# A change to a kernel

A Trainium2 kernel in Tile for eight cores. Each change is traced through the code before it is run; then its result is given, and at the end why.

## The inputs

From the reference program:

~~~python
D_MODEL = 1024
BATCH = 1
SEQ = 256
DEPTH = 2
N_META = 16
N_MIXERS = 2
POOL_WINDOWS = (2, 4, 8, 16)
N_POOL_GROUPS = len(POOL_WINDOWS)
POOL_GROUP = D_MODEL // N_POOL_GROUPS
DIFF_HEAD_DIM = 64
DIFF_HEADS = D_MODEL // (2 * DIFF_HEAD_DIM)
D_FF = 256 * ((8 * D_MODEL // 3 + 255) // 256)
Q_BLOCK = 128
EPS = 1e-6
N_POOL_LAYERS = (DEPTH + 1) // 2
N_ATTN_LAYERS = DEPTH // 2
kernel_name = 'hybrid_pool_diffattn_macaron'
_drawn_inputs = setup_float32
def setup_float32(seed: int = 0) -> dict:
    key = jax.random.key(0)
    ks = jax.random.split(key, 20)
    f32 = jnp.float32
    nrm = lambda k, s, sc: jax.random.normal(k, s, f32) * sc
    gain = lambda k, s: 1.0 + 0.02 * jax.random.normal(k, s, f32)
    NP, NA = N_POOL_LAYERS, N_ATTN_LAYERS
    return {
        'x': jax.random.normal(ks[0], (BATCH, SEQ, D_MODEL), f32),
        'meta_tokens': nrm(ks[1], (N_META, D_MODEL), 1.0),
        'ffn_norm_pre': gain(ks[2], (DEPTH, 2, D_MODEL)),
        'ffn_norm_post': gain(ks[3], (DEPTH, 2, D_MODEL)),
        'ffn_w1': nrm(ks[4], (DEPTH, 2, D_MODEL, D_FF), D_MODEL ** -0.5),
        'ffn_w3': nrm(ks[5], (DEPTH, 2, D_MODEL, D_FF), D_MODEL ** -0.5),
        'ffn_w2': nrm(ks[6], (DEPTH, 2, D_FF, D_MODEL), D_FF ** -0.5),
        'mix_norm_pre': gain(ks[7], (DEPTH, D_MODEL)),
        'mix_norm_post': gain(ks[8], (DEPTH, D_MODEL)),
        'pool_w': nrm(ks[9], (NP, N_POOL_GROUPS, POOL_GROUP, POOL_GROUP), POOL_GROUP ** -0.5),
        'pool_b': nrm(ks[10], (NP, N_POOL_GROUPS, POOL_GROUP), 0.01),
        'pool_scale': 1.0 + 0.1 * jax.random.normal(ks[11], (NP, D_MODEL), f32),
        'attn_w_qkv': nrm(ks[12], (NA, D_MODEL, 3 * D_MODEL), D_MODEL ** -0.5),
        'attn_w_o': nrm(ks[13], (NA, D_MODEL, D_MODEL), D_MODEL ** -0.5),
        'attn_lambda_q1': nrm(ks[14], (NA, DIFF_HEAD_DIM), 0.1),
        'attn_lambda_k1': nrm(ks[15], (NA, DIFF_HEAD_DIM), 0.1),
        'attn_lambda_q2': nrm(ks[16], (NA, DIFF_HEAD_DIM), 0.1),
        'attn_lambda_k2': nrm(ks[17], (NA, DIFF_HEAD_DIM), 0.1),
        'attn_subln': gain(ks[18], (NA, 2 * DIFF_HEAD_DIM)),
    }
def setup_float32(seed=0):
    import zlib
    import numpy as np
    out = dict(_drawn_inputs(seed))
    spreads = {}
    factors = {'ffn_norm_post': 3.119,
     'attn_lambda_q1': 200.0,
     'attn_subln': 200.0,
     'mix_norm_pre': 3.01,
     'mix_norm_post': 3.499}
    for name, (base, spread) in spreads.items():
        noise = np.random.default_rng([zlib.crc32(name.encode()), seed]).standard_normal(out[name].shape)
        drawn = base * np.exp(spread * noise) if base else spread * noise
        out[name] = __import__('jax').numpy.asarray(drawn.astype(out[name].dtype))
    for name, factor in factors.items():
        out[name] = (out[name] * factor).astype(out[name].dtype)
    return out
def setup_inputs():
    return {k: jnp.asarray(v).astype(jnp.bfloat16) for k, v in setup_float32(0).items()}
~~~

## The kernel

This version passes the check below. Lines that stand in the diff are not repeated here, as marked.

~~~python
import math
import concourse.bass as bass
from concourse import mybir
BF = mybir.dt.bfloat16
FP = mybir.dt.float32
HF = mybir.dt.float16
I32 = mybir.dt.int32
ALU = mybir.AluOpType
ACTF = mybir.ActivationFunctionType
AX = mybir.AxisListType
D = 1024
FF = 352
MT = (128, 128, 96)
EPS = 1e-6
HALO = 15
W_OF = (18, 16)
T0_OF = (0, 144)
LAM_INIT = 0.8 - 0.6 * math.exp(-0.3)
PRE, POST, MPRE, MPOST, PB, PS, SUB = 0, 32, 64, 80, 96, 104, 112
WINS = (2, 4, 8, 16)
def input_shard_spec():
    c8 = ("core_a", "core_b", "hbm")
    return {
        "ffn_w1": (None, None, None, c8),
        "ffn_w3": (None, None, None, c8),
        "ffn_w2": (None, None, c8, None),
        "attn_w_o": (None, c8, None),
    }
def kernel(tc, ins, outs):
    nc = tc.nc
    G8 = [list(range(8))]
    out = outs[0]
    nc.scalar.preload_act_table_set("natural_log_exp_and_others")
    with tc.sbuf_pool(name="cst", bufs=1) as cst, tc.sbuf_pool(
        name="wts", bufs=1
    ) as wts, tc.sbuf_pool(name="xch", bufs=1) as xch, tc.sbuf_pool(
        name="wrk", bufs=2
    ) as wrk, tc.psum_pool(name="ps", bufs=2) as ps, tc.tile_pool(
        name="dr", bufs=1, space=bass.MemoryType.DRAM
    ) as dr:
        x0 = wts.tile([128, D], BF, name="x0")
        x1 = wts.tile([128, D], BF, name="x1")
        xm = wts.tile([16, D], BF, name="xm")
        nc.sync.dma_start(out=x0[:], in_=ins["x"][0, 0:128, :])
        nc.scalar.dma_start(out=xm[:], in_=ins["meta_tokens"][:, :])
        vec = wts.tile([113, 128], BF, name="vec")
        nc.scalar.dma_start(out=vec[0:32, :], in_=ins["ffn_norm_pre"].rearrange("a b (t p) -> (a b t) p", p=128))
        nc.scalar.dma_start(out=vec[32:64, :], in_=ins["ffn_norm_post"].rearrange("a b (t p) -> (a b t) p", p=128))
        nc.scalar.dma_start(out=vec[64:80, :], in_=ins["mix_norm_pre"].rearrange("a (t p) -> (a t) p", p=128))
        nc.scalar.dma_start(out=vec[80:96, :], in_=ins["mix_norm_post"].rearrange("a (t p) -> (a t) p", p=128))
        nc.scalar.dma_start(out=vec[96:104, :], in_=ins["pool_b"].rearrange("a g (t p) -> (a g t) p", p=128))
        nc.scalar.dma_start(out=vec[104:112, :], in_=ins["pool_scale"].rearrange("a (t p) -> (a t) p", p=128))
        nc.scalar.dma_start(out=vec[112:113, :], in_=ins["attn_subln"][:, :])
        nc.scalar.dma_start(out=x1[:], in_=ins["x"][0, 128:256, :])
        pbr = wts.tile([1, D], BF, name="pbr")
        nc.scalar.dma_start(out=pbr[:], in_=ins["pool_b"].rearrange("a g p -> a (g p)"))
        lamv = wts.tile([1, 4, 64], BF, name="lamv")
        for i, nm in enumerate(("q1", "k1", "q2", "k2")):
            nc.scalar.dma_start(out=lamv[:, i, :], in_=ins["attn_lambda_" + nm][:, :])
# ... lines 60 to 68 stand in the diff
            for wt, st in ((w1, s1), (w3, s3)):
                for k in range(0, 8, 2):
                    pending.append((wt[:, k : k + 2, :], st[:, k : k + 2, :]))
            for m, ms in enumerate(MT):
                pending.append((w2[0:ms, m, :], s2[m * 128 : m * 128 + ms, :]))
            W1[i, j], W3[i, j], W2[i, j] = w1, w3, w2
        def pump(after=None, n=1):
            for _ in range(n):
                if not pending:
                    return
                o, i = pending.pop(0)
                d = nc.sync.dma_start(out=o, in_=i)
                if after is not None:
                    tc.add_manual_dep(d.ins, after.ins.name, mybir.DependencyInfo(mybir.DependencyClass.Sync, mybir.DependencyReason.DATA), reason="load pacing")
        load_ffn(0, 0)
        pump(n=11)
        pw = wts.tile([128, 8, 256], BF, name="pw")
        pending.append((pw[:], ins["pool_w"][0].rearrange("g (c p) d -> p (g c) d", p=128)))
        load_ffn(0, 1)
        load_ffn(1, 0)
        wqkv = wts.tile([128, 8, 3, 128], BF, name="wqkv")
        pid_s = nc.sync.partition_id()
        sq = ins["attn_w_qkv"][0].rearrange("(k p) f -> p k f", p=128)
        for n in range(3):
            for k in (0, 4):
                pending.append((wqkv[:, k : k + 4, n, :], sq[:, k : k + 4, bass.ds(pid_s * 128 + n * 1024, 128)]))
        wo = wts.tile([128, D], BF, name="wo")
        pending.append((wo[:], ins["attn_w_o"][0]))
        load_ffn(1, 1)
        o1024 = cst.tile([128, 128], BF, name="o1024")
        nc.vector.memset(o1024[:], 1.0 / 1024)
        ones_f = cst.tile([128, 296], FP, name="ones_f")
        nc.vector.memset(ones_f[:], 1.0)
        idf = cst.tile([128, 128], FP, name="idf")
        nc.gpsimd.affine_select(out=idf[:], in_=ones_f[:, 0:128], pattern=[[-1, 128]], compare_op=ALU.is_equal, fill=0.0, base=0, channel_multiplier=1)
        id_h = cst.tile([128, 128], HF, name="id_h")
        nc.vector.tensor_copy(id_h[:], idf[:])
        id_b = cst.tile([128, 128], BF, name="id_b")
        nc.vector.tensor_copy(id_b[:], idf[:])
        band = cst.tile([128, 296], BF, name="band")
# ... lines 109 to 115 stand in the diff
        nc.vector.memset(zer[:], 0.0)
        tri = cst.tile([128, 64], FP, name="tri")
        for c in range(2):
            s = slice(c * 64, c * 64 + 64)
            nc.gpsimd.affine_select(out=tri[s, :], in_=zer[s, :], pattern=[[-1, 64]], compare_op=ALU.is_ge, fill=-1e30, base=0, channel_multiplier=1)
        stk = cst.tile([128, 64], FP, name="stk")
        nc.vector.tensor_add(stk[:], idf[:, 0:64], idf[:, 64:128])
        iot = cst.tile([128, 144], FP, name="iot")
        nc.gpsimd.iota(iot[:], pattern=[[1, 144]], base=1, channel_multiplier=0, allow_small_or_imprecise_dtypes=True)
        pid = nc.vector.partition_id()
        sel = {}
        for nm, g, base in (("am", 0, 0), ("a0", 0, 16), ("b0", 1, 16), ("b1", 1, 144)):
            w = W_OF[g] + HALO
            K = T0_OF[g] - HALO - base
            t = cst.tile([128, w], BF, name="sel_" + nm)
            nc.vector.tensor_copy(t[:], band[:, bass.ds(pid * W_OF[g] + (31 + K), w)])
            sel[nm] = t
        cntA = cst.tile([128, 18], FP, name="cntA")
        nc.vector.tensor_copy(cntA[:], iot[:, bass.ds(pid * 18, 18)])
        invA = cst.tile([128, 4, 18], FP, name="invA")
        for i, w in enumerate(WINS):
            nc.vector.tensor_scalar(invA[:, i, :], cntA[:], float(w), None, ALU.min)
        nc.vector.reciprocal(invA[:], invA[:])
        vps = ps.tile([128, 113], BF, name="vps", tag="S", bufs=1)
        nc.tensor.transpose(vps[:], vec[:], id_b[0:113, 0:113])
        gv = cst.tile([128, 113], FP, name="gv")
        nc.vector.tensor_copy(gv[:], vps[:])
        nc.vector.tensor_scalar(gv[:, 32:64], gv[:, 32:64], 0.5, None, ALU.mult)
        nc.vector.tensor_scalar(gv[:, 112:113], gv[:, 112:113], 1.0 - LAM_INIT, None, ALU.mult)
        psg = cst.tile([128, 8], FP, name="psg")
        nc.vector.tensor_mul(psg[:], gv[:, PS : PS + 8], gv[:, MPOST : MPOST + 8])
        oneb = cst.tile([1, 32], BF, name="oneb")
        nc.vector.memset(oneb[:], 1.0)
        epst = cst.tile([128, 1], FP, name="epst")
        nc.vector.memset(epst[:], EPS)
        def gb(col, w):
            return gv[:, col : col + 8].unsqueeze(2).to_broadcast([128, 8, w])
        lp = cst.tile([1, 2, 64], FP, name="lp")
        nc.vector.tensor_mul(lp[:], lamv[:, 0:3:2, :], lamv[:, 1:4:2, :])
        ld = cst.tile([1, 2], FP, name="ld")
        nc.vector.tensor_reduce(ld[:], lp[:], AX.X, ALU.add)
        le = cst.tile([1, 2], FP, name="le")
        nc.scalar.activation(le[:], ld[:], ACTF.Exp)
        l1 = cst.tile([1, 1], FP, name="l1")
        nc.vector.tensor_sub(l1[:], le[:, 1:2], le[:, 0:1])
        nl = cst.tile([1, 1], FP, name="nl")
        nc.vector.tensor_scalar(nl[:], l1[:], -LAM_INIT, None, ALU.add)
        lps = ps.tile([128, 1], FP, name="lps", tag="S", bufs=1)
        nc.tensor.matmul(lps[:], ones_f[0:1, 0:128], nl[:], start=True, stop=True)
        sgn = cst.tile([128, 1], FP, name="sgn")
        nc.vector.memset(sgn[0:64, :], 1.0)
        nc.vector.tensor_copy(sgn[64:128, :], lps[64:128, :])
        def rsqrt(x, shape, tag, scale=1.0):
            l = wrk.tile(shape, FP, name="rs_l", tag=tag + "l")
            r = wrk.tile(shape, FP, name="rs_r", tag=tag + "r")
            nc.scalar.activation(l[:], x, ACTF.Ln, bias=epst[0 : shape[0], :], scale=scale)
            nc.scalar.activation(r[:], l[:], ACTF.Exp, scale=-0.5)
            return r
        h = {}
        def own(g):
            w = W_OF[g] + HALO
            hp = ps.tile([128, 8, w], FP, name="hp", tag="F", bufs=1)
            srcs = ((xm, sel["am"], 16), (x0, sel["a0"], 128)) if g == 0 else ((x0, sel["b0"], 128), (x1, sel["b1"], 128))
            for ft in range(8):
                for n, (xt, st, k) in enumerate(srcs):
                    nc.tensor.matmul(hp[:, ft, :], xt[0:k, ft * 128 : ft * 128 + 128], st[0:k, :], start=(n == 0), stop=(n == 1))
            ht = xch.tile([128, 8, w], FP, name=f"h0_{g}")
            nc.vector.tensor_copy(ht[:], hp[:])
            h[g] = ht
        hnT = {}
        def first(g):
            n = 8 * W_OF[g]
# ... lines 188 to 200 stand in the diff
            hnT[g] = t
        def hn_k(g, kt):
            t = hnT[g]
            if len(t.shape) == 3:
                return t[:, kt, :]
            return t[:, :, kt, :]
        hid_all = xch.tile([128, 3, HALO + 272], BF, name="hid_all")
        nc.vector.memset(hid_all[:, :, 0:HALO], 0.0)
        NSEM = 22
        cnt = [0]
        bufs = {}
        shared = []
        for st in range(5):
            for g in range(2):
                w = W_OF[g] + (HALO if st == 0 else 0)
                r = xch.tile([128, 8, 8, w], BF, name=f"a2r_{st}{g}")
                bufs["r", st, g] = r
                shared.append(r[:])
        for st in range(4):
            for g in range(2):
                w = W_OF[g]
                bufs["m", st, g] = xch.tile([128, 8, w], HF, name=f"agm_{st}{g}")
                e = xch.tile([128, 8, 8, w], HF, name=f"age_{st}{g}")
                bufs["e", st, g] = e
                shared.append(e[:])
        for g in range(2):
            bufs["m", 4, g] = xch.tile([W_OF[g], D], BF, name=f"fim_{g}")
            e = dr.tile([8 * W_OF[g], D], BF, name=f"fie_{g}")
            bufs["e", 4, g] = e
            shared.append(e[:])
        with tc.collective(replica_groups=G8, shared_outs=shared, sems=NSEM) as cc:
            sems = list(cc.sems)
            def a2a(st, g):
                s, r = bufs["s", st, g], bufs["r", st, g]
                sem = sems.pop()
                inc = cc.remote_dma_broadcast_einops(
                    r[:].rearrange("p r t w -> p r (t w)"),
                    s[:].rearrange("p r t w -> p r (t w)"),
                    remote_sem=sem,
                    rearrange="R p S f -> S p R f",
                )
                cc.wait_inc(sem, inc, acquire=[r[:]])
            def ag(st, g):
                m, e = bufs["m", st, g], bufs["e", st, g]
                sem = sems.pop()
                if st < 4:
                    mi = m[:].rearrange("p t w -> p (t w)")
                    eo = e[:].rearrange("p r t w -> p r (t w)")
                    pat = "R p f -> S p R f"
                else:
                    mi, eo = m[:], e[:]
                    pat = "R p f -> S (R p) f"
                inc = cc.remote_dma_broadcast_einops(eo, mi, remote_sem=sem, repeat=pat)
                cc.wait_inc(sem, inc, acquire=[e[:]])
            def down(st, g, mts, lhs, rhs, ncol, halo):
                w = W_OF[g]
# ... lines 257 to 268 stand in the diff
                                lhs(mi, f0 + f),
                                rhs(mi),
                                start=(mi == 0 and f == 0),
# ... lines 272 to 313 stand in the diff
                if st == 0:
# ... lines 315 to 389 stand in the diff
                else:
                    for n in range(4):
                        nc.vector.scalar_tensor_tensor(df[:, 2 * n : 2 * n + 2, :], srcs[n], 1.0 / WINS[n], hp[:, 2 * n : 2 * n + 2, HALO:], ALU.mult, ALU.subtract)
                Y = ps.tile([128, 8, w], FP, name="Y", tag="F", bufs=1)
                for q in range(4):
                    for dt_ in range(2):
                        t = 2 * q + dt_
# ... lines 397 to 410 stand in the diff
            KT = ((0, 72), (72, 72), (144, 128))
            VT = (vA[:, 0, :], vA[:, 1, :], vB[:])
            qz = xch.tile([128, 4, 128], HF, name="qz")
            nc.gpsimd.memset(qz[:], 0.0)
            def attn(g):
                st = 3
# ... lines 417 to 441 stand in the diff
                    nc.vector.tensor_copy(vA[:], vp[0:72, :, :])
# ... lines 443 to 455 stand in the diff
                    E = wrk.tile([128, 272], BF, name="E", tag="E")
                    sm = wrk.tile([128, 1], FP, name="sm", tag="sm")
                    nc.scalar.activation(E[:, 0:nk], S[:, 0:nk], ACTF.Exp, bias=nm[:], accum_out=sm[:])
                    rc = wrk.tile([128, 1], FP, name="rc", tag="rc")
# ... lines 460 to 476 stand in the diff
                oN = wrk.tile([128, 144], BF, name="oN", tag="oN")
# ... lines 478 to 492 stand in the diff
                ag(4, g)
                e = bufs["e", 4, g]
                if g == 0:
# ... lines 496 to 522 stand in the diff
~~~

## The check

Each version is built for the chip and then run in the instruction-level simulator with its race detector on. The run must end, and the outputs must be finite and agree with the reference within bounds. A version can fail by a data race, a semaphore race, a deadlock, NaN or inf, wrong values, a read of memory that it has not written, or a refusal by the build. The simulator fills memory that was never written with NaN and refuses most reads of bytes that still belong to an earlier tile. Tile gives a tile its slot at its first write; tiles of one tag take their slots in the order in which the code first writes them, while other ready work may be reordered; a deadlock over slots is found when the kernel is built.

## Change 1, to the kernel above

~~~diff
--- before.py
+++ after.py
@@ -60,9 +60,9 @@
         W1, W3, W2 = {}, {}, {}
         pending = []
         def load_ffn(i, j):
-            w1 = wts.tile([128, 8, FF], BF, name=f"w1_{i}{j}")
-            w3 = wts.tile([128, 8, FF], BF, name=f"w3_{i}{j}")
-            w2 = wts.tile([128, 3, D], BF, name=f"w2_{i}{j}")
+            w1 = wts.tile([128, 8, FF], BF, name=f"w1_{i}{j}", tag="w1", bufs=3)
+            w3 = wts.tile([128, 8, FF], BF, name=f"w3_{i}{j}", tag="w3", bufs=3)
+            w2 = wts.tile([128, 3, D], BF, name=f"w2_{i}{j}", tag="w2", bufs=3)
             s1 = ins["ffn_w1"][i, j].rearrange("(k p) f -> p k f", p=128)
             s3 = ins["ffn_w3"][i, j].rearrange("(k p) f -> p k f", p=128)
             s2 = ins["ffn_w2"][i, j]
@@ -109,7 +109,7 @@
         nc.gpsimd.affine_select(out=band[:], in_=ones_f[:], pattern=[[-1, 296]], compare_op=ALU.is_equal, fill=0.0, base=31, channel_multiplier=1)
         o128 = cst.tile([128, 128], BF, name="o128")
         nc.vector.memset(o128[:], 1.0 / 128)
-        warm = ps.tile([128, 128], FP, name="warm", tag="O")
+        warm = ps.tile([128, 128], FP, name="warm", tag="O", bufs=3)
         for _ in range(44):
             nc.tensor.matmul(warm[:], o1024[:], o1024[:], start=True, stop=True)
         zer = cst.tile([128, 64], FP, name="zer")
@@ -188,13 +188,13 @@
             t = xch.tile([128, 8, n], HF, name=f"hn0_{g}")
             parts = ((xm, 16, 0), (x0, 128, 16)) if g == 0 else ((x1, 128, 0),)
             for xt, k, off in parts:
-                junk = wrk.tile([128, D], BF, name="junk", tag="P")
+                junk = wrk.tile([128, D], BF, name="junk", tag="junk", bufs=1)
                 ss = wrk.tile([128, 1], FP, name="ss", tag="ss")
                 nc.scalar.activation(junk[0:k, :], xt[0:k, :], ACTF.Square, accum_out=ss[0:k, :])
                 r = rsqrt(ss[0:k, :], [k, 1], f"n1_{k}", 1.0 / D)
-                xn = wrk.tile([128, D], HF, name="xn", tag="a2s")
+                xn = wrk.tile([128, D], HF, name="xn", tag="xn", bufs=1)
                 nc.vector.tensor_scalar(xn[0:k, :], xt[0:k, :], r[:, 0:1], None, ALU.mult)
-                tp = ps.tile([128, 8, k], HF, name="tp", tag="U")
+                tp = ps.tile([128, 8, k], HF, name="tp", tag="UV", bufs=3)
                 for ft in range(8):
                     nc.tensor.transpose(tp[:, ft, :], xn[0:k, ft * 128 : ft * 128 + 128], id_h[0:k, 0:k])
                 nc.vector.tensor_mul(t[:, :, off : off + k], tp[:], gb(PRE, k))
@@ -257,12 +257,13 @@
                 if halo:
                     s = xch.tile([128, 8, 8, w + HALO], BF, name=f"a2s0_{g}")
                 else:
-                    s = wrk.tile([128, 8, 8, w], BF, name="a2s", tag="a2s")
+                    s = wrk.tile([128, 8, 8, w], BF, name="a2s", tag=f"a2s{g}", bufs=1)
                 bufs["s", st, g] = s
-                for ci, (f0, nf) in enumerate(((0, 3), (3, 3), (6, 2))):
-                    op = ps.tile([128, 3, 160], FP, name="op", tag="O")
-                    nm = len(mts)
-                    for mi, ksz in enumerate(mts):
+                chunks = ((0, 3), (3, 3), (6, 2))
+                ops = [ps.tile([128, 3, 160], FP, name="op", tag="O", bufs=3) for _ in chunks]
+                nm = len(mts)
+                for mi, ksz in enumerate(mts):
+                    for op, (f0, nf) in zip(ops, chunks):
                         for f in range(nf):
                             nc.tensor.matmul(
                                 op[:, f, 0:ncol],
@@ -272,42 +273,18 @@
                                 stop=(mi == nm - 1),
                                 skip_group_check=True,
                             )
-                    def cp(f, o, i):
-                        if ci == 1 or (ci == 2 and f == 1):
-                            nc.vector.tensor_copy(o, i)
-                        else:
-                            nc.scalar.copy(o, i)
-                    for f in range(nf):
-                        if not halo:
-                            break
-                        cp(
-                            f,
-                            s[:, :, f0 + f, HALO : HALO + w],
-                            op[:, f, HALO : HALO + 8 * w].rearrange("p (d j) -> p d j", d=8),
-                        )
-                        cp(
-                            f,
-                            s[:, :, f0 + f, 0:HALO],
-                            op[:, f, 0 : 8 * w].rearrange("p (d j) -> p d j", d=8)[:, :, 0:HALO],
-                        )
-                    if not halo:
-                        for fa, fb in ((0, nf),) if ci < 2 else ((0, 1), (1, 2)):
-                            cp(
-                                fa,
-                                s[:, :, f0 + fa : f0 + fb, :].rearrange("p d f j -> p f d j"),
-                                op[:, fa:fb, 0 : 8 * w].rearrange("p f (d j) -> p f d j", d=8),
-                            )
+                    if mi == nm - 2:
+                        yield 0.6 * (nm - 1), 0.0
+                for ci, (op, (f0, nf)) in enumerate(zip(ops, chunks)):
+                    cp = nc.vector.tensor_copy if ci == 1 else nc.scalar.copy
+                    so = s[:, :, f0 : f0 + nf, :].rearrange("p d f j -> p f d j")
+                    h0 = HALO if halo else 0
+                    cp(so[:, :, :, h0 : h0 + w], op[:, 0:nf, h0 : h0 + 8 * w].rearrange("p f (d j) -> p f d j", d=8))
+                    if halo:
+                        cp2 = nc.scalar.copy if ci == 1 else nc.vector.tensor_copy
+                        cp2(so[:, :, :, 0:HALO], op[:, 0:nf, 0 : 8 * w].rearrange("p f (d j) -> p f d j", d=8)[:, :, :, 0:HALO])
                 a2a(st, g)
-            def silu(u, ms, n):
-                a = wrk.tile([128, 144], FP, name="sl_a", tag="sl_a")[0:ms, 0:n]
-                e = wrk.tile([128, 144], FP, name="sl_e", tag="sl_e")[0:ms, 0:n]
-                nc.scalar.activation(a, u, ACTF.Abs)
-                nc.scalar.activation(e, a, ACTF.Exp, scale=-1.0)
-                nc.scalar.activation(a, e, ACTF.Ln, bias=1.0)
-                nc.vector.scalar_tensor_tensor(e, u, 0.0, a, ALU.min, ALU.subtract)
-                nc.scalar.activation(a, e, ACTF.Exp)
-                nc.vector.tensor_mul(e, a, u)
-                return e
+                yield 0.6, 3.6 if halo else 2.4
             def ffn(st, g, i, j):
                 w1, w3, w2 = W1[i, j], W3[i, j], W2[i, j]
                 n = 8 * W_OF[g]
@@ -315,75 +292,85 @@
                     hid = hid_all
                     off = HALO + T0_OF[g]
                 else:
-                    hid = wrk.tile([128, 3, 144], BF, name="hid", tag="hid")
+                    hid = wrk.tile([128, 3, 144], BF, name="hid", tag=f"hid{g}", bufs=1)
                     off = 0
-                u = ps.tile([128, 3, 144], FP, name="u", tag="U")
-                v = ps.tile([128, 3, 144], FP, name="v", tag="V")
-                for wt, pt in ((w1, u), (w3, v)):
-                    for m, ms in enumerate(MT):
+                for m, ms in enumerate(MT):
+                    uv = ps.tile([128, 2, 144], FP, name="uv", tag="UV", bufs=3)
+                    for x, wt in enumerate((w1, w3)):
                         for k in range(8):
-                            last = nc.tensor.matmul(pt[0:ms, m, 0:n], wt[:, k, m * 128 : m * 128 + ms], hn_k(g, k), start=(k == 0), stop=(k == 7))
+                            last = nc.tensor.matmul(uv[0:ms, x, 0:n], wt[:, k, m * 128 : m * 128 + ms], hn_k(g, k), start=(k == 0), stop=(k == 7))
                         pump(last)
-                for m, ms in enumerate(MT):
-                    su = silu(u[0:ms, m, 0:n], ms, n)
-                    nc.vector.tensor_mul(hid[0:ms, m, off : off + n], su, v[0:ms, m, 0:n])
+                    u, v = uv[0:ms, 0, 0:n], uv[0:ms, 1, 0:n]
+                    c = wrk.tile([128, 144], FP, name="sl_c", tag=f"sl_c{g}")[0:ms, 0:n]
+                    p = wrk.tile([128, 144], FP, name="sl_p", tag=f"sl_p{g}")[0:ms, 0:n]
+                    nc.vector.tensor_scalar(c, u, -42.0, None, ALU.max)
+                    nc.scalar.activation(p, c, ACTF.Exp, scale=-1.0)
+                    nc.vector.tensor_mul(c, c, v)
+                    nc.scalar.activation(p, p, ACTF.Ln, bias=1.0)
+                    nc.scalar.activation(p, p, ACTF.Exp, scale=-1.0)
+                    nc.vector.tensor_mul(hid[0:ms, m, off : off + n], p, c)
+                    yield 1.18, 0.0
                 halo = st == 0
                 c0 = off - HALO if halo else 0
                 ncol = n + HALO if halo else n
-                down(st, g, MT, lambda mi, ft: w2[0 : MT[mi], mi, ft * 128 : ft * 128 + 128], lambda mi: hid[0 : MT[mi], mi, c0 : c0 + ncol], ncol, halo)
+                yield from down(st, g, MT, lambda mi, ft: w2[0 : MT[mi], mi, ft * 128 : ft * 128 + 128], lambda mi: hid[0 : MT[mi], mi, c0 : c0 + ncol], ncol, halo)
             def gather_sum(st, g, ident):
                 r = bufs["r", st, g]
                 w = r.shape[3]
                 F = ps.tile([128, 8, w], FP, name="F", tag="F", bufs=1)
                 for s in range(8):
                     nc.tensor.matmul(F[:].rearrange("p t w -> p (t w)"), ident[:], r[:, s, :, :].rearrange("p t w -> p (t w)"), start=(s == 0), stop=(s == 7))
+                yield 0.6, 0.25
                 return F
-            def mean_sq(t, w):
-                P = wrk.tile([128, 8, w], BF, name="P", tag="P")
+            def mean_sq(g, t, w):
+                P = wrk.tile([128, 8, w], BF, name="P", tag=f"P{g}", bufs=1)
                 nc.scalar.activation(P[:], t, ACTF.Square)
                 S = ps.tile([128, w], FP, name="S", tag="S", bufs=1)
                 for ft in range(8):
                     nc.tensor.matmul(S[:], o1024[:], P[:, ft, :], start=(ft == 0), stop=(ft == 7))
-                return rsqrt(S[:], [128, w], "nw")
+                r = rsqrt(S[:], [128, w], f"nw{g}")
+                yield 0.25, 0.7
+                return r
             def bc(r, w):
                 return r[:].unsqueeze(1).to_broadcast([128, 8, w])
-            def update(F, Fg_of, hcur, w):
-                r1 = mean_sq(F, w)
-                Fg = wrk.tile([128, 8, w], FP, name="Fg", tag="Fg")
+            def update(g, F, Fg_of, hcur, w):
+                r1 = yield from mean_sq(g, F, w)
+                Fg = wrk.tile([128, 8, w], FP, name="Fg", tag=f"Fg{g}", bufs=1)
                 nc.vector.tensor_mul(Fg[:], *Fg_of)
                 cnt[0] += 1
                 hn_ = xch.tile([128, 8, w], FP, name=f"hnew{cnt[0]}")
                 nc.vector.tensor_mul(Fg[:], Fg[:], bc(r1, w))
                 nc.vector.tensor_add(hn_[:], Fg[:], hcur)
                 return hn_
-            def norm(o, hcur, gpre, w):
-                r2 = mean_sq(hcur, w)
-                t = wrk.tile([128, 8, w], FP, name="apn", tag="apn")
+            def norm(g, o, hcur, gpre, w):
+                r2 = yield from mean_sq(g, hcur, w)
+                t = wrk.tile([128, 8, w], FP, name="apn", tag=f"apn{g}", bufs=1)
                 nc.vector.tensor_mul(t[:], hcur, gb(gpre, w))
                 nc.vector.tensor_mul(o, t[:], bc(r2, w))
             def send_norm(st, g, gpre):
-                norm(bufs["m", st, g][:], h[g][:], gpre, W_OF[g])
+                yield from norm(g, bufs["m", st, g][:], h[g][:], gpre, W_OF[g])
                 ag(st, g)
                 hnT[g] = bufs["e", st, g]
+                yield 0.0, 2.0
             def mid_pool(g):
                 w = W_OF[g]
                 wh = w + HALO
-                F = gather_sum(0, g, id_b)
-                h1 = update(F[:], (F[:], gb(POST + 0, wh)), h[g][:], wh)
-                hp = wrk.tile([128, 8, wh], FP, name="hp_n", tag="hp_n")
-                norm(hp[:], h1[:], MPRE + 0, wh)
-                a2 = wrk.tile([128, 8, wh - 1], FP, name="pa2", tag="pa2")
-                a4 = wrk.tile([128, 6, wh - 3], FP, name="pa4", tag="pa4")
-                a8 = wrk.tile([128, 4, wh - 7], FP, name="pa8", tag="pa8")
-                a16 = wrk.tile([128, 2, w], FP, name="pa16", tag="pa16")
+                F = yield from gather_sum(0, g, id_b)
+                h1 = yield from update(g, F[:], (F[:], gb(POST + 0, wh)), h[g][:], wh)
+                hp = wrk.tile([128, 8, wh], FP, name="hp_n", tag="hp_n", bufs=1)
+                yield from norm(g, hp[:], h1[:], MPRE + 0, wh)
+                a2 = wrk.tile([128, 8, wh - 1], FP, name="pa2", tag="pa2", bufs=1)
+                a4 = wrk.tile([128, 6, wh - 3], FP, name="pa4", tag="pa4", bufs=1)
+                a8 = wrk.tile([128, 4, wh - 7], FP, name="pa8", tag="pa8", bufs=1)
+                a16 = wrk.tile([128, 2, w], FP, name="pa16", tag="pa16", bufs=1)
                 nc.vector.tensor_add(a2[:], hp[:, :, 1:], hp[:, :, 0 : wh - 1])
                 nc.vector.tensor_add(a4[:], a2[:, 2:8, 2:], a2[:, 2:8, 0 : wh - 3])
                 nc.vector.tensor_add(a8[:], a4[:, 2:6, 4:], a4[:, 2:6, 0 : wh - 7])
                 nc.vector.tensor_add(a16[:], a8[:, 2:4, 8:], a8[:, 2:4, 0:w])
                 srcs = (a2[:, 0:2, 14 : 14 + w], a4[:, 0:2, 12 : 12 + w], a8[:, 0:2, 8 : 8 + w], a16[:])
-                df = wrk.tile([128, 8, w], HF, name="df", tag="df")
+                df = wrk.tile([128, 8, w], HF, name="df", tag="df", bufs=1)
                 if g == 0:
-                    pd = wrk.tile([128, 8, w], FP, name="pd", tag="pd")
+                    pd = wrk.tile([128, 8, w], FP, name="pd", tag="pd", bufs=1)
                     for n in range(4):
                         nc.vector.tensor_mul(pd[:, 2 * n : 2 * n + 2, :], srcs[n], invA[:, n, :].unsqueeze(1).to_broadcast([128, 2, w]))
                     nc.vector.tensor_sub(df[:], pd[:], hp[:, :, HALO:])
@@ -397,14 +384,15 @@
                         nc.tensor.matmul(Y[:, t, :], pbr[:, t * 128 : t * 128 + 128], oneb[:, 0:w], start=True, stop=False)
                         for ct in range(2):
                             nc.tensor.matmul(Y[:, t, :], pw[:, 2 * q + ct, dt_ * 128 : dt_ * 128 + 128], df[:, 2 * q + ct, :], start=False, stop=(ct == 1))
-                m = wrk.tile([128, 8, w], FP, name="pm", tag="pm")
+                yield 1.5, 0.3
+                m = wrk.tile([128, 8, w], FP, name="pm", tag="pm", bufs=1)
                 nc.vector.tensor_mul(m[:], Y[:], gb(PS, w))
-                h[g] = update(m[:], (Y[:], psg[:].unsqueeze(2).to_broadcast([128, 8, w])), h1[:, :, HALO:], w)
-                send_norm(0, g, PRE + 8)
+                h[g] = yield from update(g, m[:], (Y[:], psg[:].unsqueeze(2).to_broadcast([128, 8, w])), h1[:, :, HALO:], w)
+                yield from send_norm(0, g, PRE + 8)
             def mid(st, g, ident, gpost, gpre):
-                F = gather_sum(st, g, ident)
-                h[g] = update(F[:], (F[:], gb(gpost, W_OF[g])), h[g][:], W_OF[g])
-                send_norm(st, g, gpre)
+                F = yield from gather_sum(st, g, ident)
+                h[g] = yield from update(g, F[:], (F[:], gb(gpost, W_OF[g])), h[g][:], W_OF[g])
+                yield from send_norm(st, g, gpre)
             kT = xch.tile([128, 272], HF, name="kT")
             vA = xch.tile([72, 2, 128], BF, name="vA")
             vB = xch.tile([128, 128], BF, name="vB")
@@ -417,25 +405,34 @@
                 w = W_OF[g]
                 n = 8 * w
                 t0 = T0_OF[g]
-                qp = ps.tile([128, 144], FP, name="qp", tag="U")
-                kp = ps.tile([128, 144], FP, name="kp", tag="V")
-                for k in range(8):
-                    nc.tensor.matmul(qp[:, 0:n], wqkv[:, k, 0, :], hn_k(g, k), start=(k == 0), stop=(k == 7))
-                for k in range(8):
-                    nc.tensor.matmul(kp[:, 0:n], wqkv[:, k, 1, :], hn_k(g, k), start=(k == 0), stop=(k == 7))
+                pr = []
+                for x in range(3):
+                    pt = ps.tile([128, 144], FP, name="qkv", tag="UV", bufs=3)
+                    for k in range(8):
+                        last = nc.tensor.matmul(pt[:, 0:n], wqkv[:, k, x, :], hn_k(g, k), start=(k == 0), stop=(k == 7))
+                        if k % 4 == 3:
+                            pump(last)
+                    pr.append(pt)
+                qp, kp, vtp = pr
                 q0 = 16 if g == 0 else 0
+                for a in (0, 64):
+                    nc.scalar.activation(
+                        qz[a : a + 64, 2 * g : 2 * g + 2, a : a + 64],
+                        qp[a : a + 64, q0 : q0 + 128].rearrange("p (z q) -> p z q", z=2),
+                        ACTF.Copy,
+                        scale=0.125,
+                    )
+                nc.vector.tensor_copy(kT[:, t0 : t0 + n], kp[:, 0:n])
+                vts = wrk.tile([128, 144], BF, name="vts", tag="vts")
+                nc.vector.tensor_copy(vts[:, 0:n], vtp[:, 0:n])
+                yield 1.8, 0.0
+                Ss = []
                 for qt in range(2):
-                    zi = 2 * g + qt
-                    c0 = q0 + qt * 64
-                    nc.scalar.activation(qz[0:64, zi, 0:64], qp[0:64, c0 : c0 + 64], ACTF.Copy, scale=0.125)
-                    nc.scalar.activation(qz[64:128, zi, 64:128], qp[64:128, c0 : c0 + 64], ACTF.Copy, scale=0.125)
-                nc.vector.tensor_copy(kT[:, t0 : t0 + n], kp[:, 0:n])
-                vtp = ps.tile([128, 144], FP, name="vtp", tag="U")
-                for k in range(8):
-                    nc.tensor.matmul(vtp[:, 0:n], wqkv[:, k, 2, :], hn_k(g, k), start=(k == 0), stop=(k == 7))
-                vts = wrk.tile([128, 144], BF, name="vts", tag="vts")
-                nc.scalar.copy(vts[:, 0:n], vtp[:, 0:n])
-                vp = ps.tile([128, 2, 128], BF, name="vp", tag="O")
+                    nk = t0 + q0 + qt * 64 + 64
+                    S = ps.tile([128, 272], FP, name="Sc", tag="UV", bufs=3)
+                    nc.tensor.matmul(S[:, 0:nk], qz[:, 2 * g + qt, :], kT[:, 0:nk], start=True, stop=True)
+                    Ss.append(S)
+                vp = ps.tile([128, 2, 128], BF, name="vp", tag="O", bufs=3)
                 if g == 0:
                     for q in range(2):
                         nc.tensor.transpose(vp[0:72, q, :], vts[:, q * 72 : q * 72 + 72], id_b[:])
@@ -443,13 +440,10 @@
                 else:
                     nc.tensor.transpose(vp[:, 0, :], vts[:, 0:128], id_b[:])
                     nc.vector.tensor_copy(vB[:], vp[:, 0, :])
-                oT = ps.tile([128, 128], FP, name="oT", tag="F", bufs=1)
-                for qt in range(2):
-                    zi = 2 * g + qt
+                Es, Ds = [], []
+                for qt, S in enumerate(Ss):
                     a0 = t0 + q0 + qt * 64
                     nk = a0 + 64
-                    S = ps.tile([128, 272], FP, name="Sc", tag="V")
-                    nc.tensor.matmul(S[:, 0:nk], qz[:, zi, :], kT[:, 0:nk], start=True, stop=True)
                     nc.vector.tensor_add(S[:, a0:nk], S[:, a0:nk], tri[:])
                     nm = wrk.tile([128, 1], FP, name="nm", tag="nm")
                     nc.vector.tensor_reduce(nm[:], S[:, 0:nk], AX.X, ALU.max, negate=True)
@@ -460,17 +454,33 @@
                     nc.vector.reciprocal(rc[:], sm[:])
                     Dg = wrk.tile([128, 64], BF, name="Dg", tag="Dg")
                     nc.vector.tensor_scalar(Dg[:], stk[:], rc[:], sgn[:], ALU.mult, ALU.mult)
-                    kts = [(b, min(sz, nk - b), VT[i]) for i, (b, sz) in enumerate(KT) if b < nk]
-                    aT = ps.tile([128, 3, 64], FP, name="aT", tag="O")
+                    Es.append(E)
+                    Ds.append(Dg)
+                yield 0.5, 1.8
+                oT = ps.tile([128, 128], FP, name="oT", tag="F", bufs=1)
+                kts = [
+                    [(b, min(sz, t0 + q0 + qt * 64 + 64 - b), VT[i]) for i, (b, sz) in enumerate(KT) if b < t0 + q0 + qt * 64 + 64]
+                    for qt in range(2)
+                ]
+                aTs = []
+                for qt in range(2):
+                    aT = ps.tile([128, 3, 64], FP, name="aT", tag="O", bufs=3)
+                    for i, (b, sz, _) in enumerate(kts[qt]):
+                        nc.tensor.matmul(aT[0:sz, i, :], Es[qt][:, b : b + sz], Ds[qt][:], start=True, stop=True)
+                    aTs.append(aT)
+                aSs = []
+                for qt in range(2):
                     aS = wrk.tile([128, 3, 64], BF, name="aS", tag="aS")
-                    for i, (b, sz, _) in enumerate(kts):
-                        nc.tensor.matmul(aT[0:sz, i, :], E[:, b : b + sz], Dg[:], start=True, stop=True)
-                    for i, (b, sz, _) in enumerate(kts):
-                        nc.scalar.copy(aS[0:sz, i, :], aT[0:sz, i, :])
-                    for i, (b, sz, vt) in enumerate(kts):
-                        nc.tensor.matmul(oT[:, qt * 64 : qt * 64 + 64], vt[0:sz, :], aS[0:sz, i, :], start=(i == 0), stop=(i == len(kts) - 1))
+                    for i, (b, sz, _) in enumerate(kts[qt]):
+                        (nc.scalar.copy if qt else nc.vector.tensor_copy)(aS[0:sz, i, :], aTs[qt][0:sz, i, :])
+                    aSs.append(aS)
+                yield 0.4, 0.5
+                for qt in range(2):
+                    for i, (b, sz, vt) in enumerate(kts[qt]):
+                        nc.tensor.matmul(oT[:, qt * 64 : qt * 64 + 64], vt[0:sz, :], aSs[qt][0:sz, i, :], start=(i == 0), stop=(i == len(kts[qt]) - 1))
                 sqo = wrk.tile([128, 128], BF, name="sqo", tag="sqo")
                 nc.scalar.activation(sqo[:], oT[:], ACTF.Square)
+                yield 0.3, 0.25
                 So = ps.tile([128, 128], FP, name="So", tag="S", bufs=1)
                 nc.tensor.matmul(So[:], o128[:], sqo[:], start=True, stop=True)
                 ro = rsqrt(So[:], [128, 128], "nwo")
@@ -478,15 +488,17 @@
                 if q0:
                     nc.vector.memset(oN[:, 0:q0], 0.0)
                 nc.vector.scalar_tensor_tensor(oN[:, q0 : q0 + 128], oT[:], gv[:, SUB : SUB + 1], ro[:], ALU.mult, ALU.mult)
-                down(3, g, (128,), lambda mi, ft: wo[:, ft * 128 : ft * 128 + 128], lambda mi: oN[:, 0:n], n, False)
+                yield 0.1, 0.8
+                yield from down(3, g, (128,), lambda mi, ft: wo[:, ft * 128 : ft * 128 + 128], lambda mi: oN[:, 0:n], n, False)
             def final(g):
                 w = W_OF[g]
-                F = gather_sum(4, g, id_b)
-                hh = update(F[:], (F[:], gb(POST + 24, w)), h[g][:], w)
+                F = yield from gather_sum(4, g, id_b)
+                hh = yield from update(g, F[:], (F[:], gb(POST + 24, w)), h[g][:], w)
                 hb = wrk.tile([128, 8, w], BF, name="hb", tag="hb")
                 nc.vector.tensor_copy(hb[:], hh[:])
                 m = bufs["m", 4, g]
-                tp = ps.tile([w, 8, 128], BF, name="ftp", tag="U")
+                yield 0.0, 0.3
+                tp = ps.tile([w, 8, 128], BF, name="ftp", tag="UV", bufs=3)
                 for ft in range(8):
                     nc.tensor.transpose(tp[:, ft, :], hb[:, ft, :], id_b[:])
                 nc.vector.tensor_copy(m[:].rearrange("p (t f) -> p t f", t=8), tp[:])
@@ -496,27 +508,32 @@
                     nc.sync.dma_start(out=out[0, 0:128, :], in_=e[16:144, :])
                 else:
                     nc.sync.dma_start(out=out[0, 128:256, :], in_=e[:])
+            def group(g):
+                yield from ffn(0, g, 0, 0)
+                yield from mid_pool(g)
+                yield from ffn(1, g, 0, 1)
+                yield from mid(1, g, id_b, POST + 8, PRE + 16)
+                yield from ffn(2, g, 1, 0)
+                yield from mid(2, g, id_b, POST + 16, MPRE + 8)
+                yield from attn(g)
+                yield from mid(3, g, id_b, MPOST + 8, PRE + 24)
+                yield from ffn(4, g, 1, 1)
+                yield from final(g)
             for g in range(2):
                 first(g)
             for g in range(2):
                 own(g)
-            for g in range(2):
-                ffn(0, g, 0, 0)
-            for g in range(2):
-                mid_pool(g)
-            for g in range(2):
-                ffn(1, g, 0, 1)
-            for g in range(2):
-                mid(1, g, id_b, POST + 8, PRE + 16)
-            for g in range(2):
-                ffn(2, g, 1, 0)
-            for g in range(2):
-                mid(2, g, id_b, POST + 16, MPRE + 8)
-            for g in range(2):
-                attn(g)
-            for g in range(2):
-                mid(3, g, id_b, MPOST + 8, PRE + 24)
-            for g in range(2):
-                ffn(4, g, 1, 1)
-            for g in range(2):
-                final(g)
+            live = {0: group(0), 1: group(1)}
+            ready = {0: 0.0, 1: 0.05}
+            pe = 0.0
+            with tc.manual_schedule(engines={mybir.EngineType.PE}):
+                while live:
+                    g = min(live, key=lambda x: (max(ready[x], pe), ready[x]))
+                    t = max(ready[g], pe)
+                    try:
+                        c, lat = next(live[g])
+                    except StopIteration:
+                        del live[g]
+                        continue
+                    pe = t + c
+                    ready[g] = pe + lat
~~~

### Trace

1. The hunks, in order.
 - `load_ffn`: weight tiles go from one slot each to tags `w1`, `w3`, `w2` with `bufs=3`, for four loads.
 - `warm`: tag `O` now has 3 slots.
 - `first`: `junk` and `xn` get their own one-slot SBUF tags; `tp` moves to PSUM tag `UV`, 3 slots.
 - `down`: becomes a generator. Three `op` tiles are opened together, the `mi` loop is outermost, a yield stands after `mi == nm - 2`, and the copies are merged.
 - `ffn`: one `uv` tile per `m`, a new sigmoid form, a yield per `m`.
 - `gather_sum`, `mean_sq`, `update`, `norm`, `send_norm`, `mid_pool`, `mid`: yields, and partly per-group tags.
 - `attn`: projections, scores and value steps regrouped over `UV`, `O`, `F`, `S`, with added `pump` calls.
 - `final`: yields, `ftp` in `UV`.
 - Driver: two generators, chosen by `ready` and `pe`, under `tc.manual_schedule(engines={mybir.EngineType.PE})`.

2. PSUM total. `S` 1, `F` 1, `O` 3 and `UV` 3 give 8 slots. The largest `UV` tile is `tp` `[128, 8, 128]` HF, 2048 bytes; `op` is 3*160*4 = 1920; `F` at w=33 is 1056. Each fits one bank, and the Trainium skill's page "PSUM — Partial Sum Buffer" gives 8 banks of 2 KiB. The sum is exactly 8, so there is no spare bank.

3. Weights in three slots. `w1_00`, `w1_01`, `w1_10` fill them; `w1_11` needs the slot of `w1_00`, whose last reader is the second group's `ffn(0, ...)`. Its load is entry 31 or later in `pending` (1 + 11 + 11 + 6 + 1 = 30 come first). The waiting load sits on the sync queue, and of the entries in `pending` those readers of `w1_00` need none beyond the 11 loads issued at the start. No cycle forms here.

4. Arithmetic in `ffn`. `c = max(u, -42)`, `p = exp(-c)`, then `ln(1 + p)`, then `exp(-p)`: this is sigmoid(c). At -42, exp(42) is about 1.7e18, finite in FP. `c*v*p` is silu(u)*v. `tensor_mul(c, c, v)` has one PSUM input, so it is legal on VectorE. In the `uv` bank, the `x=0` group has ended before the `x=1` start clears the bits, so nothing is lost.

5. Accumulation in `down`. `start=(mi == 0 and f == 0)` clears the bits once per `op` bank; `f=1, 2` at `mi=0` find clear bits and overwrite; later `mi` add. Each `op` is a separate bank. Sums come out right if all three `mi` are executed.

6. Copies in `down`. With halo, `so[:, :, :, 15 : 15 + w]` takes columns 15 to 15+8w and `0:HALO` takes the first 15 of each w-wide block. For g=0, w=18, the columns reach 159 of 160. Both shapes have partition plus three free dimensions on each side. Two engines read the same bank, and the tile framework orders same-bank accesses of two engines. This closes.

7. Which slots does PE need to be released by a later PE instruction? `UV` tiles are emptied by ScalarE or VectorE. `S` is emptied by the Ln. `F` in `update` is read by Square and by the `Fg` multiply, neither needing a later matmul. The `op` tiles of `down` are different: their copies come after the `mi = 2` matmuls, which stand behind `if mi == nm - 2: yield 0.6 * (nm - 1), 0.0`. With `nm = 3` the generator stops after `mi = 1` with all three `O` slots held. Question: can the other group's `down` start in that gap?

8. Running the driver. Keys are `(max(ready[x], pe), ready[x])`, with `ready = {0: 0.0, 1: 0.05}`, `pe = 0`.
 - g0 runs m0: `pe` 1.18, ready0 1.18.
 - g0 has (1.18, 1.18), g1 has (1.18, 0.05): g1 runs m0, `pe` 2.36, ready1 2.36.
 - g0 (2.36, 1.18) against g1 (2.36, 2.36): g0 runs m1, `pe` 3.54. Then g1 runs m1, `pe` 4.72.
 - g0 runs m2, `pe` 5.90, ready0 5.90. g1 runs m2, `pe` 7.08, ready1 7.08.
 - g0 (7.08, 5.90) goes on into `down`: `mi` 0 and 1 into its three `op` tiles, yields (1.2, 0.0). `pe` 8.28, ready0 8.28.
 - g0 has (8.28, 8.28), g1 has (8.28, 7.08). The smaller second element wins: g1 enters its own `down`.
 The latency of 0.0 gives g0 no priority in the tie.

9. Consequence on PE. The order written is g0 `mi` 0, 1; g1 `mi` 0, 1; g0 `mi` 2; and so on. `O` has 3 slots; `warm` has been used up and given back earlier. g0's three `op` tiles take all three at their first matmuls. g1's first matmul into its `op` needs a fourth. A slot comes free only after g0's copies, which need g0's `mi = 2` matmuls. Those stand later on PE. Could PE take them first? The block is opened with `tc.manual_schedule(engines={PE})`, which by its name fixes PE to the written order, so the free reordering that would have rescued it is given up for that engine. ScalarE and VectorE may still be reordered, but no copy of a finished `op` exists to run. The wait is circular.

10. Other places. The second group's `hid_all[:, :, 144:159]` is written by g0's m0 to m2, all written in the code before g1's `down`. `pump` is called 12 times in the two stage-0 `ffn` runs, covering `pw` and the 11 entries of (0,1). The score tiles in `attn` are freed without a later matmul. `oT` in `F` is held over `yield 0.3, 0.25` until `So`, which is a similar exposure but comes far later. Semaphores: 20 pops against 22. None comes ahead of step 9.

11. Weighing. The arithmetic, operands and bank total hold. The circular wait on tag `O` at the first `down` follows from constants alone, so it does not depend on the schedule of other engines. The one thing it rests on is that the manual schedule keeps PE in written order. The forecast is that the build finds a deadlock over the `O` slots at stage 0.

Verdict before the run: it deadlocks (chance of passing: 10 in 100).

### Result

The version deadlocked.

~~~text
concourse.bass_interp.DeadlockException: Deadlock detected!
Tile op_600 (needed by I-603, InstMatmult from kernel.py::268) is waiting for a slot of tag 'O' of pool 'ps' (bufs=3); all of that tag's slots are held by op_580, op_581, op_582.
If the tiles on a line above must be live at the same time, raise bufs= for their tag or give some of them another tag.
Core 0, ins I-604, InstMatmult from kernel.py::268 deadlocked waiting for instruction I-603, InstMatmult from kernel.py::268 to start in instruction I-604
Core 0, ins I-605, InstMatmult from kernel.py::268 deadlocked waiting for instruction I-603, InstMatmult from kernel.py::268 to start in instruction I-605
Core 0, ins I-608, InstMatmult from kernel.py::268 deadlocked waiting for instruction I-606, InstMatmult from kernels/tile_own_3
~~~

## Trying a fix

Steps 7 to 9 found it: `op_580`, `op_581`, `op_582` are the first `down`'s tiles, and `op_600` is the other group's, needed by I-603. The yield at `mi == nm - 2` parts them from the matmuls that free tag `O`. A repair must keep each `down`'s matmuls together.

~~~diff
--- before.py
+++ after.py
@@ -274,6 +274,4 @@
                                 skip_group_check=True,
                             )
-                    if mi == nm - 2:
-                        yield 0.6 * (nm - 1), 0.0
                 for ci, (op, (f0, nf)) in enumerate(zip(ops, chunks)):
                     cp = nc.vector.tensor_copy if ci == 1 else nc.scalar.copy
@@ -285,5 +283,5 @@
                         cp2(so[:, :, :, 0:HALO], op[:, 0:nf, 0 : 8 * w].rearrange("p f (d j) -> p f d j", d=8)[:, :, :, 0:HALO])
                 a2a(st, g)
-                yield 0.6, 3.6 if halo else 2.4
+                yield 0.6 * nm, 3.6 if halo else 2.4
             def ffn(st, g, i, j):
                 w1, w3, w2 = W1[i, j], W3[i, j], W2[i, j]
~~~

All matmuls of one `down` now stand together on PE, so its three `O` slots are freed by copies alone. Their cost of 1.8 stays in the driver's count. The risk is a changed order: `oT` holds `F` until `So`. Recounting the keys puts no piece of the other group in that gap, and the loads stay ahead of their readers. A fault hidden in the later `attn` or in the merged copies remains possible, but passing is likelier. Chance of passing: 83 in 100.

The patched version passed the check.

The run confirms the placing of the fault and the bank count; the patched version was not run on a chip. The patch cures the fault for the check and gives up only other work between `mi` 1 and `mi` 2. "A repair must keep each `down`'s matmuls together" is too strong: by the slot count, a driver would also serve that lets the other group write no tile of tag `O` in the gap, which bars its `vp` and `aT` in `attn` as well as its `down`; this was not run. `oT`, held over `yield 0.3, 0.25`, is another place to mend; `0.6 * nm` was not tested alone.

## Why change 1 failed

The rule is that a tile waits for a slot until all uses of the tile that holds it are done, and that an engine kept in written order cannot pass the waiting instruction to reach such a use. It comes from the code and the runs. Before the change, `down` ran whole for one group, and each `op` tile received all its matmuls and its copies before the next tile was opened.

On a chip. The build stops while the instructions are being ordered, so no program exists and nothing reaches a chip.

The trace in hindsight. The forecast before the first run was right: steps 7 to 9 decided the case, and the cause they give is the one reported. One side remark in step 10 is too broad. The score tiles are emptied by the `Exp` that writes `E`, a tag with two slots in `wrk`. One group's two `E` tiles fill it and stay held until that group's `aT` matmuls, so the other group's score slots depend on those matmuls too. This is safe where they are written earlier on PE, and it does not bear on the result. Rechecked: 11 loads per `load_ffn`, entry 31 for the first `w1_11` load, 12 pumps, 20 pops, `pe` 7.08 then 8.28. Step 9's claim that the block fixes PE order rested on a name; the message's instructions waiting one behind another fit it. Step 10's second exposure, `oT` held in `F` until `So`, is still in the patched version, which passed. The pass shows no deadlock with these constants, not that the gap is safe with others.

To carry over. When generators interleave work on an engine kept in written order, check at each yield which slots are held whose release needs a later instruction of that engine, and whether the other generator's writes in the gap need more slots of that tag than are left.
